# A change to a kernel

A Trainium2 kernel in raw Bass. Each change is traced through the code before it is run; then its result is given, and at the end why.

## The inputs

From the reference program:

~~~python
D_MODEL = 1024
BATCH = 1
SEQ = 512
DEPTH = 2
MIX_WIDTH = D_MODEL
A_HEADS = 6
A_QK_DIM = 32
A_V_DIM = 2 * A_QK_DIM
A_WIDTH = A_HEADS * A_V_DIM
POOL_WINDOWS = (2, 4, 8, 16)
POOL_GROUP_DIM = 64
POOL_GROUPS = len(POOL_WINDOWS)
POOL_WIDTH = POOL_GROUPS * POOL_GROUP_DIM
C_HEADS = 6
C_KV_GROUPS = 2
C_HEADS_PER_GROUP = C_HEADS // C_KV_GROUPS
C_HEAD_DIM = 64
C_WIDTH = C_HEADS * C_HEAD_DIM
C_KV_WIDTH = C_KV_GROUPS * C_HEAD_DIM
CMP_BLOCK = 32
CMP_STRIDE = 16
SEL_BLOCK = 64
N_SEL = 16
WINDOW = 512
N_BRANCH = 3
FORCED_SCORE = 1.0e4
D_FF = 4 * D_MODEL
ROPE_THETA = 10000.0
LN_EPS = 1e-5
RMS_EPS = 1e-6
ALPHA = (2 * DEPTH) ** 0.25
BETA = (8 * DEPTH) ** -0.25
Q_BLOCK = 128
NSA_Q_BLOCK = 64
N_IN = sum(IN_SPLITS)
kernel_name = "hymba_diffattn_pool_nsa_deepnorm"
_drawn_inputs = setup_inputs
def setup_inputs(seed: int = 0) -> dict:
    key = jax.random.key(seed)
    ks = jax.random.split(key, 22)
    def nrm(k, shape, s):
        return jax.random.normal(k, shape, jnp.float32) * s
    return {
        'x': nrm(ks[0], (BATCH, SEQ, D_MODEL), 1.0),
        'w_in': nrm(ks[1], (DEPTH, D_MODEL, N_IN), D_MODEL ** -0.5),
        'lam_q1': nrm(ks[2], (DEPTH, A_QK_DIM), 0.1),
        'lam_k1': nrm(ks[3], (DEPTH, A_QK_DIM), 0.1),
        'lam_q2': nrm(ks[4], (DEPTH, A_QK_DIM), 0.1),
        'lam_k2': nrm(ks[5], (DEPTH, A_QK_DIM), 0.1),
        'subln_g': 1.0 + nrm(ks[6], (DEPTH, A_V_DIM), 0.02),
        'w_pool': nrm(ks[7], (DEPTH, POOL_GROUPS, POOL_GROUP_DIM, POOL_GROUP_DIM), POOL_GROUP_DIM ** -0.5),
        'pool_scale': 1.0 + nrm(ks[8], (DEPTH, POOL_WIDTH), 0.1),
        'cmp_pe_k': nrm(ks[9], (DEPTH, CMP_BLOCK, C_HEAD_DIM), 0.1),
        'cmp_pe_v': nrm(ks[10], (DEPTH, CMP_BLOCK, C_HEAD_DIM), 0.1),
        'w_cmp_k': nrm(ks[11], (DEPTH, CMP_BLOCK, C_HEAD_DIM, C_HEAD_DIM), (CMP_BLOCK * C_HEAD_DIM) ** -0.5),
        'w_cmp_v': nrm(ks[12], (DEPTH, CMP_BLOCK, C_HEAD_DIM, C_HEAD_DIM), (CMP_BLOCK * C_HEAD_DIM) ** -0.5),
        'w_out': nrm(ks[13], (DEPTH, MIX_WIDTH, D_MODEL), BETA * MIX_WIDTH ** -0.5),
        'ln1_g': 1.0 + nrm(ks[14], (DEPTH, D_MODEL), 0.02),
        'ln1_b': nrm(ks[15], (DEPTH, D_MODEL), 0.02),
        'w_up': nrm(ks[16], (DEPTH, D_MODEL, D_FF), D_MODEL ** -0.5),
        'w_down': nrm(ks[17], (DEPTH, D_FF, D_MODEL), BETA * D_FF ** -0.5),
        'ln2_g': 1.0 + nrm(ks[18], (DEPTH, D_MODEL), 0.02),
        'ln2_b': nrm(ks[19], (DEPTH, D_MODEL), 0.02),
    }
def setup_inputs(seed=0):
    import zlib
    import numpy as np
    out = dict(_drawn_inputs(seed))
    spreads = {}
    factors = {'lam_q1': 2.785,
     'lam_k1': 3.65,
     'lam_q2': 4.552,
     'subln_g': 8.0,
     'pool_scale': 2.735,
     'cmp_pe_k': 8.0,
     'cmp_pe_v': 3.469}
    for name, (base, spread) in spreads.items():
        noise = np.random.default_rng([zlib.crc32(name.encode()), seed]).standard_normal(out[name].shape)
        drawn = base * np.exp(spread * noise) if base else spread * noise
        out[name] = __import__('jax').numpy.asarray(drawn.astype(out[name].dtype))
    for name, factor in factors.items():
        out[name] = (out[name] * factor).astype(out[name].dtype)
    return out
~~~

## The kernel

This version passes the check below. Parts that the changes do not touch are left out, as marked.

~~~python
from contextlib import ExitStack
import numpy as np
from concourse import mybir
F32 = mybir.dt.float32
F32R = mybir.dt.float32r
BF16 = mybir.dt.bfloat16
ALU = mybir.AluOpType
ACT = mybir.ActivationFunctionType
AX = mybir.AxisListType
P = 128
SEQ, D, DEPTH = 512, 1024, 2
TT = SEQ // P
KT = D // P
A_HEADS, A_DQ, DV = 6, 32, 64
C_HEADS, HG = 6, 3
N_IN = 2578
GATES = 18
WINDOWS = (2, 4, 8, 16)
N_CMP = 31
ALPHA = (2 * DEPTH) ** 0.25
LN_EPS, RMS_EPS = 1e-5, 1e-6
A_SCALE, C_SCALE = A_DQ ** -0.5, 64 ** -0.5
NEG = -1.0e30
O_VA, O_U, O_QC, O_KCM, O_VCM, O_KSL, O_VSL, O_KWI, O_VWI, O_G = (
    768, 1152, 1408, 1792, 1920, 2048, 2176, 2304, 2432, 2560)
T_QA, T_KA, T_VCM, T_U, T_QC, T_KCM, T_KSL, T_KWI, T_END = 0, 384, 768, 896, 1152, 1536, 1664, 1792, 1920
V_A, V_SL, V_WI, V_END = 0, 384, 512, 640
PIECES = ((0, 768, True, T_QA), (O_VA, 384, False, V_A), (O_U, 256, "boxes", 0),
          (O_QC, 384, "by_half", T_QC),
          (O_KCM, 128, True, T_KCM), (O_VCM, 128, True, T_VCM), (O_KSL, 128, True, T_KSL),
          (O_VSL, 128, False, V_SL), (O_KWI, 128, True, T_KWI), (O_VWI, 128, False, V_WI), (O_G, GATES, None, 0))
Q_KA, Q_VCM, Q_U, Q_QC, Q_KCM, Q_KSL, Q_KWI = 3, 6, 7, 9, 12, 13, 14
TURN_EARLY = ((12, 4), (6, 5), (0, 6), (3, 7)), ((1, 0), (4, 1), (2, 2), (5, 3))
N_MLP = 16
PARAMS = 20
M_POOL, M_C, M_A = 0, 2, 5
MLP = (("up", 0), ("up", 1), ("up", 2), ("up", 3), ("down", 0), ("down", 1), ("up", 4), ("up", 5),
       ("down", 2), ("down", 3), ("up", 6), ("up", 7), ("down", 4), ("down", 5), ("down", 6), ("down", 7))
IN_COLS = (((0, 384),), ((384, 384),), ((O_KCM, 256),), ((O_QC, 384),), ((O_VA, 384),), ((O_KSL, 128), (O_KWI, 128), (O_G, GATES)),
           ((O_U, 256), (O_VSL, 128), (O_VWI, 128)))
IN_CHUNKS = len(IN_COLS)
LAST = IN_CHUNKS - 1
U_IN, U_LAST, U_OUT, U_MLP = 0, 4 * LAST, 4 * IN_CHUNKS, 4 * IN_CHUNKS + 8
UNITS = U_MLP + 4 * N_MLP
RING = 4
TURN_BANK = (4, 0)
PARTS = ((0, 1), (2,), (3,))
BOTH = 6
PAIR = 2 * len(PARTS)
TASKS_A = 3 * PAIR
TILES_C = (((2, 0), (0, 0)), ((2, 1), (0, 1)), ((1, 0), (1, 1)), ((3, 0),), ((3, 1),))
PAIR_C = len(TILES_C)
TASKS = TASKS_A + 3 * PAIR_C
LAST_BANK, P_BANK = 4, 5
LAST_AT = {0: (0, 1), 1: (2,), 2: (3,), 3: (4,), 4: (5,), 5: (6,), 6: (7,), 7: (8,), 8: (9,), 9: (10,), 10: (11,), 11: (12,),
           12: (13, 14), 13: (15,)}
LAST_COPIED = {2: 0, 6: 1, 10: 2, 14: 3}
V_BANK = (7, 4)
OUT_SPLIT = (20, 25, 26, 30)
OUT_LOW = (22, 26, 27, 32)
SIDE = {2: (("compress", 0, 5), ("turn", 9, 6)), 4: (("turn", 10, 5), ("turn", 11, 6)), 6: (("cmp_scores", 0, 5), ("cmp_scores", 1, 6)),
# ... lines 62 to 64 left out
SIDES = sum(len(v) for v in SIDE.values())
SIDE_FIRST = {t: sum(len(SIDE[v]) for v in SIDE if v < t) for t in SIDE}
SIDE_END = {t: SIDE_FIRST[t] + len(SIDE[t]) for t in SIDE}
K_ID, K_BLK = 0, 128
K_ROPE = 256
ROPE_W = 16 + 32 + 16 + 32 + 32 + 64 + 32 + 64
R_CAQ, R_SAQ, R_CAK, R_SAK, R_CCK, R_SCK, R_CCQ, R_SCQ = 0, 16, 48, 64, 96, 128, 192, 224
BAND = P + 16
K_BAND = K_ROPE + TT * ROPE_W
K_FIRST = K_BAND + 4 * BAND
K_CM = K_FIRST + 4 * P
K_CB = K_CM + TT
K_LAM = K_CB + TT * 32
K_HALF = K_LAM + 2 * DEPTH
K_END = K_HALF + 1
K_MASK = K_END
# ... lines 81 to 89 left out
    def table(dim):
        inv = np.float32(1.0) / np.float32(10000.0) ** (np.arange(0, dim, 2, dtype=np.float32) / np.float32(dim))
        ang = np.arange(SEQ, dtype=np.float32)[:, None] * inv[None, :].astype(np.float32)
        c, s = np.cos(ang)[t], np.sin(ang)[t]
        return c, np.concatenate([-s, s], -1)
# ... lines 95 to 113 left out
def task(t):
    if t < TASKS_A:
        tiles = [(i, t % 2) for i in PARTS[t // 2 % len(PARTS)]]
        pair = t // PAIR
    else:
        tiles = TILES_C[(t - TASKS_A) % PAIR_C]
        pair = (t - TASKS_A) // PAIR_C
    by_tile = sorted(tiles)
    return pair, [(by_tile.index((i, m)), i, m, P * (i + 1), P * sum(j + 1 for j, _ in tiles[:a])) for a, (i, m) in enumerate(tiles)]
def both_maps(t):
    tiles = task(t)[1]
    return len(tiles) == 2 and tiles[0][1] == tiles[1][1]
def task_width(t):
    return sum(n for _, _, _, n, _ in task(t)[1])
def turns(t):
    return t >= TASKS_A or t % 2 == 1
def turn_number(t):
    return t // 2 if t < TASKS_A else TASKS_A // 2 + t - TASKS_A
TURNS = turn_number(TASKS)
def pieces(u):
    if u < U_OUT:
        return len(IN_COLS[u // 4])
    return {U_OUT + 1: 2, U_OUT + 2: 3, U_OUT + 5: 2, U_OUT + 6: 3}.get(u, 1)
PER_LAYER = dict(
# ... lines 138 to 140 left out
    in_copied=IN_CHUNKS * TT, roped_a=TT, roped_m=TT, roped_c=TT, last_done=3, roped_k=TT, bank_done=3 * 3,
# ... lines 142 to 150 left out
CHUNKS = [("in", c) for c in range(IN_CHUNKS)] + [("out", 0), ("out", 1)] + list(MLP)
def build(nc, x, w_in, lam_q1, lam_k1, lam_q2, lam_k2, subln_g, w_pool, pool_scale, cmp_pe_k, cmp_pe_v,
          w_cmp_k, w_cmp_v, w_out, ln1_g, ln1_b, w_up, w_down, ln2_g, ln2_b, consts, out):
    ctx = ExitStack()
    with ctx:
        top = [16512]
        def at(name, offset, shape, dt=F32):
            return nc.alloc_sbuf_tensor_at(name, [P] + list(shape), dt, offset=offset)
        def room(nbytes):
            top[0] += nbytes
            return top[0] - nbytes
        def sb(name, shape, dt=F32):
            size = int(np.prod(shape)) * (2 if dt == BF16 else 4)
            return at(name, room((size + 31) // 32 * 32), shape, dt)
# ... lines 165 to 174 left out
        xt_hi, xt_lo = at("xt_hi", ra, [KT, SEQ], F32R), at("xt_lo", ra + 16384, [KT, SEQ], F32R)
# ... lines 176 to 217 left out
        ps = ctx.enter_context(nc.psum_tensor("ps", [P, 8, 512], F32))
        def probs_of(t):
            return probs_a[:, t % 3] if t < TASKS_A else probs[:, t % 2]
        def turned_of(t):
            return (pt_a if t < TASKS_A else p_t)[:, turn_number(t) % 2]
        def x_part(kt):
            return tmp[:, kt % 4 // 2, 256 * (kt % 2):256 * (kt % 2) + 256]
        def kept_of(col):
            if col < T_VCM:
                return proj_a, col
            return (proj_b, col - T_VCM) if col < T_KSL else (proj_k, col - T_KSL)
        def turned_source(q, tt):
            kept, col = kept_of(q * P)
            return kept[:, tt, col:col + P]
        def sem(name):
            return ctx.enter_context(nc.semaphore(name))
        def raw_landed(layer, u):
            before = layer * sum(pieces(v) for v in range(u % RING, UNITS, RING))
            return 16 * (before + sum(pieces(v) for v in range(u % RING, u + 1, RING)))
        def nth(name, layer, n):
            return layer * PER_LAYER[name] + n
# ... lines 239 to 252 left out
        s_unit_used = sem("unit_used")
# ... lines 254 to 263 left out
        s_in_copied = sem("in_copied")
        s_roped_a = sem("roped_a")
# ... lines 266 to 271 left out
        s_turned_act = sem("turned_act")
        s_turned_dve = sem("turned_dve")
# ... lines 274 to 309 left out
        def unit_width(u):
            kind, c = CHUNKS[u // 4]
            return sum(n for _, n in IN_COLS[c]) if kind == "in" else 512
        def unit_of(ring, u):
            return ring[:, u % RING].rearrange("p (k c) -> p k c", k=2)[:, :, 0:unit_width(u)]
# ... lines 315 to 329 left out
        def rotate(tensor_tensor, link, tt, parts):
            base = parts[0][0]
            flat = ktmp[:] if base >= T_KSL else tmp[:].rearrange("p a c -> p (a c)")
            kept, off = kept_of(base)
            off = base - off
            k = K_ROPE + ROPE_W * tt
            for col, heads, dim, _, sc in parts:
                w, half = heads * dim, dim // 2
                xv = kept[:, tt, col - off:col - off + w].rearrange("p (h a d) -> p h a d", a=2, d=half)
                tv = flat[:, col - base:col - base + w].rearrange("p (h a d) -> p h a d", a=2, d=half)
                for a in range(2):
                    s = kc[:, k + sc + a * half:k + sc + (a + 1) * half].unsqueeze(1).to_broadcast([P, heads, half])
                    last = tensor_tensor(tv[:, :, a, :], xv[:, :, 1 - a, :], s, ALU.mult)
            link(last)
            for col, heads, dim, cc, _ in parts:
                w, half = heads * dim, dim // 2
                c = kc[:, k + cc:k + cc + half].unsqueeze(1).to_broadcast([P, 2 * heads, half])
                xf = kept[:, tt, col - off:col - off + w].rearrange("p (h d) -> p h d", d=half)
                last = tensor_tensor(xf, xf, c, ALU.mult)
            link(last)
            total = sum(h * d for _, h, d, _, _ in parts)
            whole = kept[:, tt, base - off:base - off + total]
            return tensor_tensor(whole, whole, flat[:, 0:total], ALU.add)
        @block.sync
        def _(sp):
            sp.dma_start(xres[:, 0, 0:512], x[0, 0:P, 0:512]).then_inc(s_x_in[0], 16)
            def unit(layer, u):
# ... lines 357 to 374 left out
                else:
                    for hh in range(2):
                        r = 640 + 192 * hh
                        sp.dma_start(to[64 * hh:64 * hh + 64], w_out[layer, r:r + 128, cols].rearrange("(k p) c -> p k c", p=64)) \
                            .then_inc(s_raw[u % RING], 16)
            def parameters(layer, first, end):
                loads = []
                for n, a in enumerate((ln1_g, ln1_b, ln2_g, ln2_b)):
# ... lines 383 to 432 left out
        def _(pool):
            chain = [0]
            def link(ins):
                ins.then_inc(s_chain_pool, 1)
                chain[0] += 1
                pool.wait_ge(s_chain_pool, chain[0])
            def split(layer, a, b):
                for u in range(a, b):
                    g = layer * UNITS + u
                    pool.wait_ge(s_hi_ready, nth("hi_ready", layer, u + 1))
                    if g >= RING:
                        pool.wait_ge(s_unit_used, g - RING + 1)
                    nc.gpsimd.tensor_tensor(unit_of(w_lo, u), unit_of(raw, u), unit_of(w_hi, u).bitcast(F32),
                                            ALU.subtract).then_inc(s_lo_ready, 1)
            def rstd_of(layer, ln):
                for tt in range(TT):
                    pool.wait_ge(s_stats, nth("stats", layer, TT * ln + tt + 1))
                    nc.gpsimd.tensor_tensor(rstd[:, tt:tt + 1], mv[:, tt, 1:2], kc[:, K_HALF:K_HALF + 1], ALU.pow) \
                        .then_inc(s_rstd, 1)
# ... lines 452 to 468 left out
            for layer in range(DEPTH):
                split(layer, 4, U_LAST - 2)
                pool.wait_ge(s_const_in, 32)
                pool.wait_ge(s_turned_act, nth("turned_act", layer, 2))
                pool.wait_ge(s_par_ready, nth("par_ready", layer, 1))
                pool.wait_ge(s_value_weights, nth("value_weights", layer, 16))
                link(rows_to_compress(1))
                split(layer, U_LAST - 2, U_LAST)
                link(rows_to_compress(0))
                nc.gpsimd.memset(ktmp[:, 0:1], 0.0).then_inc(s_cmp_rows, 1)
                split(layer, U_LAST, U_OUT)
                def rope_k(tt):
                    pool.wait_ge(s_in_copied, nth("in_copied", layer, TT * (LAST - 1) + tt + 1))
                    rotate(nc.gpsimd.tensor_tensor, link, tt, ((T_KSL, 4, 64, R_CCK, R_SCK),)).then_inc(s_roped_k, 1)
                    pool.wait_ge(s_roped_k, nth("roped_k", layer, tt + 1))
                def over24(a):
                    return cst[:, a, :].rearrange("p (i s) -> p i s", i=TT).unsqueeze(3).to_broadcast([P, TT, 6, 32])
                pool.wait_ge(s_cmp_rows, nth("cmp_rows", layer, 1))
                for tt in range(TT):
                    rope_k(tt)
                pool.wait_ge(s_cmp_max, nth("cmp_max", layer, 1))
                nc.gpsimd.tensor_tensor(cmp_s, cmp_s, over24(0), ALU.subtract).then_inc(s_cmp_shifted, 1)
                pool.wait_ge(s_cmp_factor, nth("cmp_factor", layer, 1))
                nc.gpsimd.tensor_tensor(cmp_s, cmp_s, over24(3), ALU.mult).then_inc(s_cmp_probs, 1)
                split(layer, U_OUT + 4, U_MLP + 2)
# ... lines 494 to 499 left out
        def _(pe):
# ... lines 501 to 521 left out
            def gemm_halves(layer, ln, s, bank):
                up = CHUNKS[s][0] == "up"
                for half in range(2):
                    cols = slice(256 * half, 256 * half + 256)
                    banks = range(4) if up else (2 * half, 2 * half + 1)
                    steps = [(k, banks) for k in range(KT)]
                    if up and half == 0:
                        steps[0:2] = [(0, (0, 1, 2)), (1, (0, 1, 2)), (0, (3,)), (1, (3,))]
                    ready = 0
                    for k, some in steps:
                        u = 4 * s + k // 2
                        if k >= ready:
                            if half == 0 and k % 2 == 0:
                                pe.wait_ge(s_lo_ready, nth("lo_ready", layer, u + 1))
                                pe.wait_ge(s_hi_ready, nth("hi_ready", layer, u + 1))
                            pe.wait_ge(s_xt_ready, nth("xt_ready", layer, 2 * KT * ln + KT * half + k + 1))
                            ready = k + 1
                        for b in some:
                            if up and half == 0 and k == 0:
                                pe.wait_ge(s_out_added, nth("out_added", layer, b + 1))
                            if up:
                                last = products(s, k, b, bank, xt_hi, xt_lo, cols)
                            else:
                                last = products(s, k, b, bank, xt_hi, xt_lo)
                        if half and k % 2:
                            last.then_inc(s_unit_used, 1)
                        if half == 0 and k == 4:
                            turn_half(layer, ln, 1)
            def products(s, k, b, bank, a_hi, a_lo, cols=slice(0, SEQ)):
# ... lines 551 to 562 left out
                return mm(o, a_hi[:, k, c], wl, start=False, stop=end)
            def gemm(layer, s, bank, a_hi, a_lo, ready, units=range(4), by_bank=0, ahead=None, halfway=None, between=None):
                def unit_ready(q):
                    pe.wait_ge(s_lo_ready, nth("lo_ready", layer, 4 * s + q + 1))
                    pe.wait_ge(s_hi_ready, nth("hi_ready", layer, 4 * s + q + 1))
                for q in units:
                    if by_bank and q >= by_bank:
                        break
                    unit_ready(q)
                    for k in (2 * q, 2 * q + 1):
                        ready(k)
                        for b in range(4):
                            last = products(s, k, b, bank, a_hi, a_lo)
                    last.then_inc(s_unit_used, 1)
                    if q == 1 and halfway:
                        halfway()
                if by_bank:
                    for b in range(4):
                        for k in range(2 * by_bank, KT):
                            if b == 0:
                                if k % 2 == 0:
                                    unit_ready(k // 2)
                                ready(k)
                            last = products(s, k, b, bank, a_hi, a_lo)
                            if b == 3 and k % 2:
                                last.then_inc(s_unit_used, 1)
                            if b == 3 and k == 5 and ahead:
                                ahead()
                        if b < 3:
                            last.then_inc(s_bank_done, 1)
                        if b < 2 and between:
                            between(b)
# ... lines 595 to 608 left out
            def scores_of_both(layer, t):
                if t:
                    pe.wait_ge(s_exped, nth("exped", layer, t))
                pair, tiles = task(t)
                masks([ps[:, bank, :] for bank in range(4)], tiles)
                for _, i, _, n, at_ in tiles:
                    for m in range(2):
                        for hh in range(2):
                            r = 32 * (2 * hh + m)
                            last = mm(ps[:, 2 * m + hh, at_:at_ + n], qa[pair][r:r + 32, i * P:n], ka[r:r + 32, pair, 0:n],
                                      start=False, stop=True, skip_group_check=True)
                last.then_inc(s_scores, 2)
# ... lines 621 to 645 left out
            def turn_p(layer, t):
                pe.wait_ge(s_probs, nth("probs", layer, t + 1))
                pe.wait_ge(s_p_copied, nth("p_copied", layer, turn_number(t)))
                if t == 1:
                    pe.wait_ge(s_in_copied, nth("in_copied", layer, TT * LAST))
                if t < TASKS_A and t - 1 in SIDE:
                    pe.wait_ge(s_side_emptied, nth("side_emptied", layer, SIDE_END[t - 1]))
                for hh in range(2):
                    for j in range(task_width(t) // P):
                        last = nc.tensor.transpose(ps[:, P_BANK + hh, j * P:(j + 1) * P], probs_of(t)[:, hh, j * P:(j + 1) * P], ident)
                last.then_inc(s_p_turned, 1)
            def values(layer, t):
# ... lines 658 to 662 left out
                elif t == TASKS_A:
                    pe.wait_ge(s_in_copied, nth("in_copied", layer, TT * IN_CHUNKS))
                    pe.wait_ge(s_oa_squared, nth("oa_squared", layer, 3))
                elif t == TASKS_A + PAIR_C:
# ... lines 667 to 692 left out
            def side(layer, t):
                if SIDE_FIRST[t]:
                    pe.wait_ge(s_side_emptied, nth("side_emptied", layer, SIDE_FIRST[t]))
                for kind, c, bank in SIDE[t]:
                    side_step(layer, kind, c, bank)
            def side_step(layer, kind, c, bank):
# ... lines 699 to 737 left out
                else:
                    pe.wait_ge(s_cmp_probs, nth("cmp_probs", layer, 1))
                    pe.wait_ge(s_in_copied, nth("in_copied", layer, TT * IN_CHUNKS))
                    for i in range(2):
                        for m, rl in ((0, P), (1, 64)):
                            o = 256 * i + 128 * m
                            src = cmp_s[:, 2 * c + i, 4 * m:4 * m + rl // 32, :].rearrange("p s n -> p (s n)")
                            last = nc.tensor.transpose(ps[0:rl, bank, o:o + P], src, ident)
                last.then_inc(s_side_ready, 1)
            def turn_early(layer, n):
                pe.wait_ge(s_roped_a, nth("roped_a", layer, TT))
                if n == 0:
                    pe.wait_ge(s_roped_m, nth("roped_m", layer, TT))
                    pe.wait_ge(s_in_copied, nth("in_copied", layer, 4 * TT))
                else:
                    pe.wait_ge(s_in_copied, nth("in_copied", layer, 5 * TT))
                for q, bank in TURN_EARLY[n]:
                    for tt in range(TT):
                        last = nc.tensor.transpose(ps[:, bank, tt * P:(tt + 1) * P], turned_source(q, tt), ident)
                    last.then_inc(s_turned, 1)
            def last_chunk(layer, n):
                b, q = n // 4, n % 4
                if q == 0:
                    pe.wait_ge(s_in_copied, nth("in_copied", layer, TT * LAST + b if b else TT * (LAST - 1) + 1))
                for k in (2 * q, 2 * q + 1):
                    if b == 0 and k % 2 == 0:
                        pe.wait_ge(s_lo_ready, nth("lo_ready", layer, U_LAST + k // 2 + 1))
                        pe.wait_ge(s_hi_ready, nth("hi_ready", layer, U_LAST + k // 2 + 1))
                    last = products(LAST, k, b, LAST_BANK - b, xt_hi, xt_lo)
                    if b == 3 and k % 2:
                        last.then_inc(s_unit_used, 1)
                    elif k == KT - 1:
                        last.then_inc(s_last_done, 1)
            pe.wait_ge(s_ident_in, 16)
            for layer in range(DEPTH):
                if layer == 0:
                    turn_half(0, 0, 0)
                for k, s in enumerate(range(LAST)):
                    if k >= 2:
                        pe.wait_ge(s_in_copied, nth("in_copied", layer, TT * (k - 1)))
                    if k == 2:
                        pe.wait_ge(s_par_ready, nth("par_ready", layer, 1))
                    if k == LAST - 1:
                        pe.wait_ge(s_turned_act, nth("turned_act", layer, 2))
                        pe.wait_ge(s_turned_dve, nth("turned_dve", layer, 2))
                    def turn_parameters():
                        pe.wait_ge(s_params, nth("params", layer, PER_LAYER["params"]))
                        pe.wait_ge(s_xt_ready, nth("xt_ready", layer, 2 * KT))
                        pe.wait_ge(s_in_copied, nth("in_copied", layer, 1))
                        nc.tensor.transpose(ps[:, 0, 0:32], ln_raw[0:32, :], ident[0:32, 0:32])
                        for n in range(2):
                            last = nc.tensor.transpose(ps[:, 0, 32 + 32 * n:64 + 32 * n], pe_raw[0:32, n, :], ident[0:32, 0:32])
                        last.then_inc(s_par_turned, 1)
                    def first_scores(t):
                        if t == 0:
                            pe.wait_ge(s_masks, 1)
                            pe.wait_ge(s_turned_dve, nth("turned_dve", layer, 4))
                            pe.wait_ge(s_turned_act, nth("turned_act", layer, 4))
                            scores_of_both(layer, 0)
                    if k == 0:
                        gemm_halves(layer, 0, s, 0)
                    else:
                        gemm(layer, s, 4 * (k % 2), xt_hi, xt_lo, lambda kt: None, by_bank=2 if k == LAST - 1 else 0,
                             halfway=(lambda: turn_early(layer, k - 4)) if k >= 4 else turn_parameters if k == 1 else None,
                             between=first_scores if k == LAST - 1 else None)
                def mixed(k):
                    if k == M_POOL:
                        pe.wait_ge(s_pool_mixed, nth("pool_mixed", layer, 2))
                    elif k >= M_A:
                        pe.wait_ge(s_oa_mixed, nth("oa_mixed", layer, k - M_A + 1))
                    elif k >= M_C:
                        pe.wait_ge(s_oc_mixed, nth("oc_mixed", layer, k - M_C + 1))
                def first_of_out(layer, t):
                    pe.wait_ge(s_exped, nth("exped", layer, t + 1))
                    pe.wait_ge(s_lo_ready, nth("lo_ready", layer, U_OUT + 1))
                    pe.wait_ge(s_hi_ready, nth("hi_ready", layer, U_OUT + 1))
                    for k in range(2):
                        mixed(k)
                        for b in (2 * (t % 2), 2 * (t % 2) + 1):
                            last = products(IN_CHUNKS, k, b, 0, mt_hi, mt_lo)
                    if t == TASKS - 1:
                        last.then_inc(s_unit_used, 1)
                def second_of_out(layer, k):
                    pe.wait_ge(s_lo_ready, nth("lo_ready", layer, U_OUT + 2))
                    pe.wait_ge(s_hi_ready, nth("hi_ready", layer, U_OUT + 2))
                    mixed(k)
                    for b in range(4):
                        last = products(IN_CHUNKS, k, b, 0, mt_hi, mt_lo)
                    if k == 3:
                        last.then_inc(s_unit_used, 1)
                for t in range(TASKS):
                    if t < 2 * BOTH - 2 and t % 2:
# ... lines 830 to 851 left out
                for k in range(N_MLP):
# ... lines 853 to 859 left out
                    else:
                        g = c // 2
                        a = (he_hi, he_lo) if g % 2 == 0 else (mt_hi, mt_lo)
                        gemm(layer, IN_CHUNKS + 2 + k, 4 * ((k + 1) % 2), *a,
                             lambda kt: pe.wait_ge(s_hid_ready, nth("hid_ready", layer, 8 * g + kt + 1)), by_bank=0 if k < N_MLP - 1 else 2 if layer < DEPTH - 1 else 1,
                             ahead=(lambda: turn_half(layer + 1, 0, 0)) if layer < DEPTH - 1 else None)
        @block.scalar
        def _(act):
            A = nc.scalar.activation
            done = [0]
            def split_to(layer, end):
                for u in range(done[0], min(end, UNITS)):
                    g = layer * UNITS + u
                    act.wait_ge(s_raw[u % RING], raw_landed(layer, u))
                    if g >= RING:
                        act.wait_ge(s_unit_used, g - RING + 1)
                    A(unit_of(w_hi, u), unit_of(raw, u), ACT.Copy).then_inc(s_hi_ready, 1)
                done[0] = max(done[0], min(end, UNITS))
            def scale_x(layer, ln, half, tiles=range(KT)):
                gi = 2 if ln == 0 else 0
                for kt in tiles:
                    s = 2 * KT * ln + KT * half + kt
                    act.wait_ge(s_xt_turned, nth("xt_turned", layer, KT * ln + 4 * half + kt // 2 + 1))
                    if KT * half + kt >= 4:
                        act.wait_ge(s_xt_ready, nth("xt_ready", layer, s - 3))
                    A(x_part(kt), ps[:, TURN_BANK[ln] + kt // 2, 256 * (kt % 2):256 * (kt % 2) + 256], ACT.Identity,
                      scale=lnp[:, gi, kt:kt + 1], bias=lnp[:, gi + 1, kt:kt + 1]).then_inc(s_xt_scaled, 1)
            def split_and_scale(layer, ln, u):
                split_to(layer, u + (2 if layer or ln else 1))
                scale_x(layer, ln, 0, (0, 1))
                if layer == 0 and ln == 0:
                    split_to(layer, 2)
                scale_x(layer, ln, 0, (2, 3))
                split_to(layer, u + 3)
                scale_x(layer, ln, 0, (4, 5))
                split_to(layer, u + 4)
                scale_x(layer, ln, 0, (6, 7))
                scale_x(layer, ln, 1)
            def copy_in(layer, k, b):
                bank = LAST_BANK if k == LAST else 4 * (k % 2) + b
                at_ = 0
                for c0, wide in IN_COLS[k]:
                    for o, n, turn, to in PIECES:
                        lo, hi = max(o, c0), min(o + n, c0 + wide)
                        if lo >= hi:
                            continue
                        from_ = ps[:, bank, at_ + lo - c0:at_ + hi - c0]
                        to += lo - o
                        if turn is None:
                            last = A(gates[:, b, :], from_, ACT.Exp, scale=-1.0)
                            continue
                        if turn == "boxes":
                            last = A(boxes[:, :, b, :], from_.rearrange("p (c d) -> p c d", c=2), ACT.Copy)
                            continue
                        kept, to = kept_of(to) if turn else (proj_v, to)
                        to = kept[:, b, to:to + hi - lo]
                        if turn == "by_half":
                            to = to.rearrange("p (j g d) -> p g j d", j=HG, g=2)
                            from_ = from_.rearrange("p (g j d) -> p g j d", j=HG, g=2)
                        last = A(to, from_, ACT.Copy)
                    at_ += wide
                last.then_inc(s_in_copied, 1)
            def copy_early(layer, n):
                act.wait_ge(s_turned, nth("turned", layer, n + 1))
                q, bank = TURN_EARLY[n // 4][n % 4]
                to = ka[:, q - Q_KA, :] if q < Q_VCM else kvcm[:, 0 if q == Q_KCM else 1, :]
                A(to, ps[:, bank, :], ACT.Copy).then_inc(s_turned_act, 1)
            act.dma_start(ident, consts[:, K_ID:K_ID + P]).then_inc(s_ident_in, 16)
            act.dma_start(xres[:, 1, 0:512], x[0, P:2 * P, 0:512]).then_inc(s_x_in[1], 16)
            act.dma_start(xres[:, 1, 512:D], x[0, P:2 * P, 512:D]).then_inc(s_x_rest[1], 16)
            act.wait_ge(s_ones, 1)
            A(rstd[:, 0:1], lams[:, 6:7], ACT.Copy)
            for layer in range(DEPTH):
                done[0] = 0
                split_and_scale(layer, 0, 0)
                act.wait_ge(s_const_in, 32)
                for n in range(1, U_LAST - 1):
                    if n == 6:
                        act.wait_ge(s_par_turned, nth("par_turned", layer, 1))
                        A(lnp[:].rearrange("p a k -> p (a k)"), ps[:, 0, 0:32], ACT.Copy)
                        A(pe_t[:].rearrange("p a l -> p (a l)"), ps[:, 0, 32:96], ACT.Copy).then_inc(s_par_ready, 1)
                    split_to(layer, n + RING)
                    if n == 18:
                        copy_early(layer, 0)
                        copy_early(layer, 1)
                        act.wait_ge(s_lam_dot, nth("lam_dot", layer, 1))
                        A(lams[:, 2:4], lams[:, 0:2], ACT.Exp).then_inc(s_lam_exp, 1)
                    if n >= 4 and n % 4 < 2:
                        act.wait_ge(s_unit_used, nth("unit_used", layer, n // 4 * 4))
                        copy_in(layer, n // 4 - 1, 2 * (n % 4))
                        copy_in(layer, n // 4 - 1, 2 * (n % 4) + 1)
                copy_early(layer, 5)
                copy_early(layer, 7)
                def side(t):
                    for n, (kind, c, bank) in enumerate(SIDE[t]):
                        if kind in ("turn", "box", "compress", "cmp_turn") or (kind == "square_sums" and c == 0):
                            act.wait_ge(s_side_ready, nth("side_ready", layer, SIDE_FIRST[t] + n + 1))
                            side_step(kind, c, ps[:, bank, :])
# ... lines 958 to 989 left out
                def copy_p(t):
                    n, turn = task_width(t), turn_number(t)
                    act.wait_ge(s_p_turned, nth("p_turned", layer, turn + 1))
                    if turn >= 2:
                        act.wait_ge(s_pv, nth("pv", layer, turn - 1))
                    A(turned_of(t)[:, :, 0:n], ps[:, P_BANK:P_BANK + 2, 0:n], ACT.Copy).then_inc(s_p_copied, 1)
                def oc_high(pair):
                    act.wait_ge(s_pv, nth("pv", layer, turn_number(TASKS_A + PAIR_C * (pair + 1))))
                    A(mt_hi[:, M_C + pair], ps[:, V_BANK[pair % 2], :], ACT.Copy).then_inc(s_oc_hi, 1)
# ... lines 999 to 1004 left out
                split_to(layer, U_OUT - 1)
                act.wait_ge(s_unit_used, nth("unit_used", layer, U_LAST))
                copy_in(layer, LAST - 1, 3)
                split_to(layer, U_OUT)
                for t in range(TASKS):
# ... lines 1010 to 1019 left out
                    if t in LAST_COPIED:
# ... lines 1021 to 1023 left out
                        else:
                            act.wait_ge(s_unit_used, nth("unit_used", layer, U_OUT))
                        copy_in(layer, LAST, b)
                    if t - 1 in SIDE:
# ... lines 1028 to 1053 left out
                for k in range(N_MLP):
# ... lines 1055 to 1059 left out
                    for b in range(4):
                        split_to(layer, U_MLP + 4 * k + b + RING)
                        if kind == "up":
                            g, f = c // 2, 4 * (c % 2) + b
                            if g >= 2 and f == 0:
                                used = U_MLP + 4 * (MLP.index(("down", 2 * (g - 2) + 1)) + 1)
                                act.wait_ge(s_unit_used, nth("unit_used", layer, used))
                            act.wait_ge(s_mlp_evac, nth("mlp_evac", layer, 4 * (k - 1) + b + 1))
                            A((mt_hi if g % 2 else he_hi)[:, f], tmp[:, f % 2], ACT.Copy).then_inc(s_hid_hi, 1)
        @block.vector
        def _(dve):
            V = nc.vector
            chain = [0]
            def link(ins):
                ins.then_inc(s_chain_dve, 1)
                chain[0] += 1
                dve.wait_ge(s_chain_dve, chain[0])
            def split_x(layer, ln, half, tiles=range(KT)):
                cols = slice(256 * half, 256 * half + 256)
                for kt in tiles:
                    dve.wait_ge(s_xt_scaled, nth("xt_scaled", layer, 2 * KT * ln + KT * half + kt + 1))
                    link(V.tensor_copy(xt_hi[:, kt, cols], x_part(kt)))
                    V.tensor_tensor(xt_lo[:, kt, cols], x_part(kt), xt_hi[:, kt, cols].bitcast(F32), ALU.subtract) \
                        .then_inc(s_xt_ready, 1)
            def low_unit(layer, u):
                g = layer * UNITS + u
                if g:
                    dve.wait_ge(s_lo_ready, nth("lo_ready", layer, u))
                dve.wait_ge(s_hi_ready, nth("hi_ready", layer, u + 1))
                if g >= RING:
                    dve.wait_ge(s_unit_used, g - RING + 1)
                V.tensor_tensor(unit_of(w_lo, u), unit_of(raw, u), unit_of(w_hi, u).bitcast(F32), ALU.subtract) \
                    .then_inc(s_lo_ready, 1)
            def affine_rows(layer, ln):
                dve.wait_ge(s_rows, nth("rows", layer, 32 * (ln + 1)))
                for tt in range(TT):
                    link(V.tensor_tensor(xres[:, tt], xres[:, tt], rows[:, 0], ALU.mult))
                    last = V.tensor_tensor(xres[:, tt], xres[:, tt], rows[:, 1], ALU.add)
                    if ln:
                        last.then_inc(s_out_normed, 1)
                    elif tt == TT - 1:
                        last.then_inc(s_rows_used, 1)
            def half_stats(tt, half):
                return V.bn_stats(bst[:, tt, half, :], xres[:, tt, 512 * half:512 * half + 512])
            def normalise(layer, ln, tt):
                dve.wait_ge(s_rstd, nth("rstd", layer, TT * ln + tt + 1))
                V.tensor_scalar(xres[:, tt], xres[:, tt], mv[:, tt, 0:1], rstd[:, tt:tt + 1], ALU.subtract, ALU.mult) \
                    .then_inc(s_x_normed, 1)
            def finish_rows(layer, ln, add):
# ... lines 1109 to 1111 left out
                def sums_of(tt):
                    if tt < 3:
                        dve.wait_ge(s_bank_done, nth("bank_done", layer, 3 * (ln + 1) + tt + 1))
                    else:
                        dve.wait_ge(s_unit_used, nth("unit_used", layer, UNITS if ln else U_OUT + 8))
                    add(tt)
                    link(half_stats(tt, 1))
                    link(V.bn_aggr(mv[:, tt, :], bst[:, tt].rearrange("p a s -> p (a s)")))
                    V.tensor_scalar(mv[:, tt, 1:2], mv[:, tt, 1:2], LN_EPS, None, ALU.add).then_inc(s_stats, 1)
                def scale_and_shift(tt, parts=1):
                    dve.wait_ge(s_rstd, nth("rstd", layer, TT + tt + 1))
                    dve.wait_ge(s_out_centred, tt + 1)
                    n = D // parts
                    for c in range(0, D, n):
                        xs = xres[:, tt, c:c + n]
                        V.scalar_tensor_tensor(xs, xs, rstd[:, tt:tt + 1], rows[:, 1, c:c + n], ALU.mult, ALU.add).then_inc(s_out_last, 1)
# ... lines 1128 to 1158 left out
            for layer in range(DEPTH):
# ... lines 1160 to 1184 left out
                V.tensor_scalar(subg[:, 1:2], subg[:, 0:1], kc[:, K_LAM + 2 * layer + 1:K_LAM + 2 * layer + 2], None, ALU.mult)
                dve.wait_ge(s_in_copied, nth("in_copied", layer, 2 * TT))
                for tt in range(TT):
                    rotate(V.tensor_tensor, link, tt, ((T_QA, 12, 32, R_CAQ, R_SAQ), (T_KA, 12, 32, R_CAK, R_SAK))).then_inc(s_roped_a, 1)
                    dve.wait_ge(s_roped_a, nth("roped_a", layer, tt + 1))
                dve.wait_ge(s_in_copied, nth("in_copied", layer, 3 * TT))
                for tt in range(TT):
                    rotate(V.tensor_tensor, link, tt, ((T_KCM, 2, 64, R_CCK, R_SCK),)).then_inc(s_roped_m, 1)
                    dve.wait_ge(s_roped_m, nth("roped_m", layer, tt + 1))
                dve.wait_ge(s_in_copied, nth("in_copied", layer, 4 * TT))
                def copy_early(n):
                    q, bank = TURN_EARLY[n // 4][n % 4]
                    dve.wait_ge(s_turned, nth("turned", layer, n + 1))
                    V.tensor_copy(qa[q][:] if q < Q_KA else ka[:, q - Q_KA, :], ps[:, bank, :]).then_inc(s_turned_dve, 1)
                for tt in range(TT):
                    if tt == TT - 1:
                        copy_early(2)
                        copy_early(3)
                    rotate(V.tensor_tensor, link, tt, ((T_QC, 6, 64, R_CCQ, R_SCQ),)).then_inc(s_roped_c, 1)
                    dve.wait_ge(s_roped_c, nth("roped_c", layer, tt + 1))
                dve.wait_ge(s_lam_exp, nth("lam_exp", layer, 1))
# ... lines 1206 to 1209 left out
                def negative_max(t):
                    dve.wait_ge(s_scores, nth("scores", layer, t + 1))
                    b = 2 * (t % 2)
                    tiles = task(t)[1]
                    if both_maps(t):
                        n = tiles[0][3]
                        last = V.tensor_reduce(negmax[:, t % 2], ps[:, b:b + 2, 0:2 * n].rearrange("p h (m n) -> p m h n", m=2),
                                               AX.X, ALU.max, negate=True)
                    else:
                        for a, _, _, n, at_ in tiles:
                            last = V.tensor_reduce(negmax[:, t % 2, a, :], ps[:, b:b + 2, at_:at_ + n], AX.X, ALU.max, negate=True)
                    last.then_inc(s_negmax, 1)
                def side(t):
                    for n, (kind, c, bank) in enumerate(SIDE[t]):
                        if kind in ("cmp_scores", "pool") or (kind == "square_sums" and c):
                            dve.wait_ge(s_side_ready, nth("side_ready", layer, SIDE_FIRST[t] + n + 1))
                            side_step(kind, c, ps[:, bank, :])
# ... lines 1227 to 1270 left out
                def oc_low(pair):
                    dve.wait_ge(s_oc_hi, nth("oc_hi", layer, pair + 1))
                    V.tensor_tensor(mt_lo[:, M_C + pair], ps[:, V_BANK[pair % 2], :], mt_hi[:, M_C + pair].bitcast(F32),
                                    ALU.subtract).then_inc(s_oc_mixed, 1)
                negative_max(0)
                for t in range(TASKS):
# ... lines 1277 to 1297 left out
                    if t == 4:
                        dve.wait_ge(s_in_copied, nth("in_copied", layer, TT * LAST))
                        link(V.tensor_scalar(gates[:], gates[:], 1.0, None, ALU.add))
                        link(V.reciprocal(gates[:], gates[:]))
# ... lines 1302 to 1316 left out
                def oa_low(c):
                    dve.wait_ge(s_oa_hi, nth("oa_hi", layer, c + 1))
                    V.tensor_tensor(mt_lo[:, M_A + c], oa[:, c], mt_hi[:, M_A + c].bitcast(F32), ALU.subtract) \
                        .then_inc(s_oa_mixed, 1)
# ... lines 1321 to 1327 left out
                def add_bank(tt, half, bank, alpha):
                    xs = xres[:, tt, 512 * half:512 * half + 512]
                    if alpha:
                        return V.scalar_tensor_tensor(xs, xs, ALPHA, ps[:, bank + tt, :], ALU.mult, ALU.add)
                    return V.tensor_tensor(xs, xs, ps[:, bank + tt, :], ALU.add)
# ... lines 1333 to 1336 left out
                def add_second(tt):
                    add_bank(tt, 1, 4, True).then_inc(s_out_added, 1)
                    dve.wait_ge(s_out_added, nth("out_added", layer, tt + 1))
# ... lines 1340 to 1350 left out
                        def low(b):
                            f = 4 * (c % 2) + b
                            dve.wait_ge(s_hid_hi, nth("hid_hi", layer, 4 * c + b + 1))
                            V.tensor_tensor(lo[:, f], tmp[:, f % 2], hi[:, f].bitcast(F32), ALU.subtract) \
                                .then_inc(s_hid_ready, 1)
# ... lines 1356 to 1367 left out
                        def add(tt):
                            add_bank(tt, half, bank, g == 0).then_inc(s_mlp_evac, 1)
                            dve.wait_ge(s_mlp_evac, nth("mlp_evac", layer, 4 * k + tt + 1))
# ... lines 1371 to 1377 left out
INPUTS = ("x", "w_in", "lam_q1", "lam_k1", "lam_q2", "lam_k2", "subln_g", "w_pool", "pool_scale", "cmp_pe_k",
          "cmp_pe_v", "w_cmp_k", "w_cmp_v", "w_out", "ln1_g", "ln1_b", "w_up", "w_down", "ln2_g", "ln2_b")
def kernel(**inputs):
# ... lines 1381 to 1384 left out
    for name in INPUTS + ("consts",):
        a = np.ascontiguousarray(shape_constants() if name == "consts" else inputs[name])
        arrays[f"in_{name}"] = a
        args.append(nc.dram_tensor(f"in_{name}", a.shape, mybir.dt.from_np(a.dtype), kind="ExternalInput").ap())
    args.append(nc.dram_tensor("out_x", (1, SEQ, D), F32, kind="ExternalOutput").ap())
# ... lines 1390 to 1393 left out
~~~

## The check

Each version is built for the chip and then run in the instruction-level simulator with its race detector on. The run must end, and the outputs must be finite and agree with the reference within bounds. A version can fail by a data race, a semaphore race, a deadlock, NaN or inf, wrong values, a read of memory that it has not written, or a refusal by the build. The simulator fills memory that was never written with NaN and refuses most reads of bytes that still belong to an earlier tile. The race detector takes semaphore waits and drains, with what follows from them, as order. Queue order serves between TensorE's matmuls and transposes, except in the row-tile case below; on another engine it does not order a compute instruction's write after an earlier compute instruction's read, whatever the distance. It also counts as data races, when nothing orders them, two engines on one PSUM bank and 32-partition quadrant, reads included; two matmuls from different row tiles of one tiling mode into one bank and quadrant; and two Pool instructions in which different Q7 cores both read or both write the same 16 partitions, the cores being counted from each operand's start partition. A wait on an engine's compute instruction covers its earlier compute instructions. Most reads of SBUF or PSUM bytes last written under another tensor's name are refused, padding included.

## Change 1, to the kernel above

~~~diff
--- before.py
+++ after.py
@@ -30,16 +30,17 @@
           (O_KCM, 128, True, T_KCM), (O_VCM, 128, True, T_VCM), (O_KSL, 128, True, T_KSL),
           (O_VSL, 128, False, V_SL), (O_KWI, 128, True, T_KWI), (O_VWI, 128, False, V_WI), (O_G, GATES, None, 0))
 Q_KA, Q_VCM, Q_U, Q_QC, Q_KCM, Q_KSL, Q_KWI = 3, 6, 7, 9, 12, 13, 14
-TURN_EARLY = ((12, 4), (6, 5), (0, 6), (3, 7)), ((1, 0), (4, 1), (2, 2), (5, 3))
+TURN_EARLY = (12, 0), (6, 1), (0, 2), (3, 3), (1, 0), (4, 1), (2, 2), (5, 3)
 N_MLP = 16
 PARAMS = 20
 M_POOL, M_C, M_A = 0, 2, 5
 MLP = (("up", 0), ("up", 1), ("up", 2), ("up", 3), ("down", 0), ("down", 1), ("up", 4), ("up", 5),
        ("down", 2), ("down", 3), ("up", 6), ("up", 7), ("down", 4), ("down", 5), ("down", 6), ("down", 7))
-IN_COLS = (((0, 384),), ((384, 384),), ((O_KCM, 256),), ((O_QC, 384),), ((O_VA, 384),), ((O_KSL, 128), (O_KWI, 128), (O_G, GATES)),
+IN_COLS = (((0, 384),), ((384, 384),), ((O_KCM, 384), (O_KWI, 128)), ((O_QC, 384), (O_G, GATES)), ((O_VA, 384),),
            ((O_U, 256), (O_VSL, 128), (O_VWI, 128)))
 IN_CHUNKS = len(IN_COLS)
 LAST = IN_CHUNKS - 1
+IN_BANK = (0, 4, 0, 4, 4)
 U_IN, U_LAST, U_OUT, U_MLP = 0, 4 * LAST, 4 * IN_CHUNKS, 4 * IN_CHUNKS + 8
 UNITS = U_MLP + 4 * N_MLP
 RING = 4
@@ -478,7 +479,7 @@
                 nc.gpsimd.memset(ktmp[:, 0:1], 0.0).then_inc(s_cmp_rows, 1)
                 split(layer, U_LAST, U_OUT)
                 def rope_k(tt):
-                    pool.wait_ge(s_in_copied, nth("in_copied", layer, TT * (LAST - 1) + tt + 1))
+                    pool.wait_ge(s_in_copied, nth("in_copied", layer, TT * 2 + tt + 1))
                     rotate(nc.gpsimd.tensor_tensor, link, tt, ((T_KSL, 4, 64, R_CCK, R_SCK),)).then_inc(s_roped_k, 1)
                     pool.wait_ge(s_roped_k, nth("roped_k", layer, tt + 1))
                 def over24(a):
@@ -744,14 +745,16 @@
                             src = cmp_s[:, 2 * c + i, 4 * m:4 * m + rl // 32, :].rearrange("p s n -> p (s n)")
                             last = nc.tensor.transpose(ps[0:rl, bank, o:o + P], src, ident)
                 last.then_inc(s_side_ready, 1)
-            def turn_early(layer, n):
-                pe.wait_ge(s_roped_a, nth("roped_a", layer, TT))
-                if n == 0:
+            def turn_early(layer, first, end):
+                if first == 0:
                     pe.wait_ge(s_roped_m, nth("roped_m", layer, TT))
-                    pe.wait_ge(s_in_copied, nth("in_copied", layer, 4 * TT))
+                    pe.wait_ge(s_in_copied, nth("in_copied", layer, 3 * TT))
+                elif first == 2:
+                    pe.wait_ge(s_roped_a, nth("roped_a", layer, TT))
+                    pe.wait_ge(s_turned_act, nth("turned_act", layer, 2))
                 else:
-                    pe.wait_ge(s_in_copied, nth("in_copied", layer, 5 * TT))
-                for q, bank in TURN_EARLY[n]:
+                    pe.wait_ge(s_turned_dve, nth("turned_dve", layer, 2))
+                for q, bank in TURN_EARLY[first:end]:
                     for tt in range(TT):
                         last = nc.tensor.transpose(ps[:, bank, tt * P:(tt + 1) * P], turned_source(q, tt), ident)
                     last.then_inc(s_turned, 1)
@@ -778,8 +781,8 @@
                     if k == 2:
                         pe.wait_ge(s_par_ready, nth("par_ready", layer, 1))
                     if k == LAST - 1:
-                        pe.wait_ge(s_turned_act, nth("turned_act", layer, 2))
-                        pe.wait_ge(s_turned_dve, nth("turned_dve", layer, 2))
+                        turn_early(layer, 2, 6)
+                        pe.wait_ge(s_in_copied, nth("in_copied", layer, TT * k))
                     def turn_parameters():
                         pe.wait_ge(s_params, nth("params", layer, PER_LAYER["params"]))
                         pe.wait_ge(s_xt_ready, nth("xt_ready", layer, 2 * KT))
@@ -797,8 +800,9 @@
                     if k == 0:
                         gemm_halves(layer, 0, s, 0)
                     else:
-                        gemm(layer, s, 4 * (k % 2), xt_hi, xt_lo, lambda kt: None, by_bank=2 if k == LAST - 1 else 0,
-                             halfway=(lambda: turn_early(layer, k - 4)) if k >= 4 else turn_parameters if k == 1 else None,
+                        halves = {LAST - 2: (0, 2), LAST - 1: (6, 8)}
+                        gemm(layer, s, IN_BANK[k], xt_hi, xt_lo, lambda kt: None, by_bank=2 if k == LAST - 1 else 0,
+                             halfway=(lambda: turn_early(layer, *halves[k])) if k in halves else turn_parameters if k == 1 else None,
                              between=first_scores if k == LAST - 1 else None)
                 def mixed(k):
                     if k == M_POOL:
@@ -896,7 +900,7 @@
                 scale_x(layer, ln, 0, (6, 7))
                 scale_x(layer, ln, 1)
             def copy_in(layer, k, b):
-                bank = LAST_BANK if k == LAST else 4 * (k % 2) + b
+                bank = LAST_BANK if k == LAST else IN_BANK[k] + b
                 at_ = 0
                 for c0, wide in IN_COLS[k]:
                     for o, n, turn, to in PIECES:
@@ -921,7 +925,7 @@
                 last.then_inc(s_in_copied, 1)
             def copy_early(layer, n):
                 act.wait_ge(s_turned, nth("turned", layer, n + 1))
-                q, bank = TURN_EARLY[n // 4][n % 4]
+                q, bank = TURN_EARLY[n]
                 to = ka[:, q - Q_KA, :] if q < Q_VCM else kvcm[:, 0 if q == Q_KCM else 1, :]
                 A(to, ps[:, bank, :], ACT.Copy).then_inc(s_turned_act, 1)
             act.dma_start(ident, consts[:, K_ID:K_ID + P]).then_inc(s_ident_in, 16)
@@ -938,13 +942,18 @@
                         act.wait_ge(s_par_turned, nth("par_turned", layer, 1))
                         A(lnp[:].rearrange("p a k -> p (a k)"), ps[:, 0, 0:32], ACT.Copy)
                         A(pe_t[:].rearrange("p a l -> p (a l)"), ps[:, 0, 32:96], ACT.Copy).then_inc(s_par_ready, 1)
+                    if n == U_LAST - 4:
+                        act.wait_ge(s_unit_used, nth("unit_used", layer, n))
+                        for b in range(TT):
+                            copy_in(layer, n // 4 - 1, b)
                     split_to(layer, n + RING)
-                    if n == 18:
+                    if n == 14:
                         copy_early(layer, 0)
                         copy_early(layer, 1)
+                    if n == 18:
                         act.wait_ge(s_lam_dot, nth("lam_dot", layer, 1))
                         A(lams[:, 2:4], lams[:, 0:2], ACT.Exp).then_inc(s_lam_exp, 1)
-                    if n >= 4 and n % 4 < 2:
+                    if 4 <= n < U_LAST - 4 and n % 4 < 2:
                         act.wait_ge(s_unit_used, nth("unit_used", layer, n // 4 * 4))
                         copy_in(layer, n // 4 - 1, 2 * (n % 4))
                         copy_in(layer, n // 4 - 1, 2 * (n % 4) + 1)
@@ -1193,7 +1202,7 @@
                     dve.wait_ge(s_roped_m, nth("roped_m", layer, tt + 1))
                 dve.wait_ge(s_in_copied, nth("in_copied", layer, 4 * TT))
                 def copy_early(n):
-                    q, bank = TURN_EARLY[n // 4][n % 4]
+                    q, bank = TURN_EARLY[n]
                     dve.wait_ge(s_turned, nth("turned", layer, n + 1))
                     V.tensor_copy(qa[q][:] if q < Q_KA else ka[:, q - Q_KA, :], ps[:, bank, :]).then_inc(s_turned_dve, 1)
                 for tt in range(TT):
~~~

### Trace

1. The diff, hunk by hunk.
 - `TURN_EARLY` becomes flat: turns 0 to 7 in banks 0,1,2,3,0,1,2,3.
 - `IN_COLS` goes from 7 chunks to 6, so LAST=5, U_LAST=20, U_OUT=24, UNITS=96. `IN_BANK=(0,4,0,4,4)` is new.
 - Pool `rope_k` waits for `TT * 2 + tt + 1`.
 - PE `turn_early(first, end)` has waits on `s_roped_m`, `s_in_copied`, `s_roped_a`, `s_turned_act` and `s_turned_dve`.
 - The PE loop calls `turn_early(layer, 2, 6)` before chunk 4, then waits for in_copied 16. Halfway calls are (0,2) in chunk 3 and (6,8) in chunk 4.
 - ACT `copy_in` uses `IN_BANK`. Chunk 3 is copied whole at n=16, and `copy_early(0)` and `(1)` move to n=14.
 - DVE `copy_early` indexes the flat tuple.

2. Columns and widths. Chunk 2 is 1792..2176 (KCM, VCM, KSL) plus KWI, 512 wide. Chunk 3 is QC plus gates, 402. Chunk 4 is VA, 384. Chunk 5 is U, VSL, VWI, 512. With chunks 0 and 1 every piece occurs once. `unit_of` slices at most 512, as the MLP units do, and one bank holds 512 fp32. In `copy_in`, O_KSL starts at bank column 256 and KWI at `at_`=384; both go to `proj_k` through `kept_of`. The gates take columns 384:402. `"by_half"` takes only the QC range. Every slice is in range.

3. Counts. `pieces(u)` follows `IN_COLS`, so `raw_landed` adapts. `PER_LAYER` has `in_copied=IN_CHUNKS*TT`=24. The increments are chunks 0..3 in the ACT loop (16), chunk 4 (20) and the last chunk (24). UNITS is a multiple of RING, so slots still line up across layers. The `turned` entry and the loading code in `unit` and `parameters` are partly unprinted, so nothing is concluded from them.

4. The ACT loop is n=1..18. The copies are n=4,5 for chunk 0, 8,9 for chunk 1, 12,13 for chunk 2, and n=16 for chunk 3. The bound `n < U_LAST - 4` stops n=16,17 from copying again. Chunk 4 is left to the later code, whose printed end is `copy_in(layer, LAST - 1, 3)`. Order 0,1,2,3,4 is what the `s_in_copied` waits assume.

5. Does ACT at n=14 deadlock with PE? `split_to(18)` needs for unit 17 `s_unit_used` 14. Unit 13 is q=1 of chunk 3, and `last.then_inc(s_unit_used, 1)` comes before `halfway()`. `copy_early(0)` then waits for turned 1. PE gives it after roped_m 4 and in_copied 12. ACT finished copy 12 at n=13, and of the in_copied counts DVE's roped_m needs only 12. No edge returns to ACT at n=14.

6. n=16 waits for unit_used 16. PE's units 14 and 15 need hi_ready 16, reached by n=12, and lo values from Pool's `split(layer, 4, 18)`, which needs at most unit_used 14. PE finishes chunk 3. ACT then copies chunk 3, reaching in_copied 16, before `split_to(20)`. At n=17, unit 20 needs unit_used 17, which PE posts at q=0 of chunk 4. PE gets there after `turn_early(2,6)` (roped_a, turned_act 2 from n=14) and in_copied 16. At n=18, unit 21 needs unit_used 18, posted before the halfway call. This part runs forward.

7. Pool after unit 17 waits for turned_act 2, par_ready and value_weights. The first two come at n=14 and n=6. Its units 18 and 19 follow `rows_to_compress(1)`; PE needs them only after the halfway call in chunk 4, and turned_act 2 does not depend on them. When the value-weight DMA is issued is not printed.

8. Halfway in chunk 4 needs turned_dve 2. DVE reaches `copy_early(2)` and `(3)` after in_copied 16 and three roped_c rotations; those turns were posted before chunk 4 began. DVE's later `s_lam_exp` comes from ACT at n=18, which needs only unit_used 18. So `first_scores`' turned_dve 4 and turned_act 4 can be met: ACT's copies 5 and 7 follow the loop with no wait on the bank results of chunk 4. DVE's other two copies are in an unprinted stretch.

9. PSUM, bank by bank. Banks 0..3 hold chunk 2 until in_copied 12, and `turn_early(0,2)` waits for `3 * TT` before writing banks 0 and 1. Turns 2,3 write banks 2,3, covered by the same wait. Turns 4,5 rewrite banks 0,1 after `s_turned_act` 2, that is after ACT read turns 0 and 1. Turns 6,7 rewrite banks 2,3 after `s_turned_dve` 2, that is after DVE read turns 2 and 3. Scores write banks 0..3 after all eight copies. Each reuse has its reader's completion in front.

10. Banks 4..7. Chunk 1 is copied before chunk 3 by PE's k=3 wait for in_copied 8. Chunk 3 (banks 4..7) is followed by chunk 4 in the same banks. Does chunk 4 overwrite unread chunk 3? The generic wait at k=4 is only 12, but the added `nth("in_copied", layer, TT * k)` is 16 and stands before `gemm`. ACT reads banks 4..7 while PE turns into 0..3, which are other banks. The last chunk waits for 17 on its first bank, after chunk 4's bank 4 is copied.

11. Turn sources. Turn 0 is q=12 (KCM, rotated, roped_m); turn 1 is q=6 (VCM), covered by in_copied 12. Turns 2..7 read Q and K of branch A after `roped_a` 4, and the halves call for 6 and 7 comes later on the same engine. QC is not among them; DVE's rotation still waits for `4 * TT`, now exactly chunk 3.

12. Moved readers. VA is now copied last but one, at 17..20. Does PE read `proj_v` earlier? The first turned probabilities are task 1, and `turn_p` there waits for `TT * LAST`=20, so values that use them follow that wait. KSL and KWI are both in chunk 2, so `rope_k`'s wait 8+tt+1 covers row tile tt. Gates are read by DVE after 20, although written by 16.

13. Earlier writes. `proj_k` and `gates` are now filled in chunks 2 and 3. For layer 1, ACT is behind PE's chunks of that layer, hence behind the whole of layer 0's mixing. Whether `proj_k` shares bytes with another buffer is in unprinted allocations, so no fault is shown there.

14. Operands: `copy_in` and the turns keep their engines, dtypes and start partition 0; the new 512-wide chunk is as wide as the last one already was. ACT reads PSUM and writes SBUF, as the skill allows.

15. Weighing: no printed line gives a race or a cycle. The riskiest new access is chunk 4's product into banks 4..7 straight after chunk 3, closed by `pe.wait_ge(s_in_copied, nth("in_copied", layer, TT * k))`; next is the reuse of banks 0..3 for turns 4..7, closed by the turned_act and turned_dve waits. What remains is unprinted load order and aliasing. The forecast is a pass.

Verdict before the run: it passes the check (chance of passing: 80 in 100).

### Result

The version passed the check. It also gave the right result on a Trainium2 chip.

## Why change 1 passed

A near version deadlocked:

~~~text
DeadlockException: Deadlock detected!
simulate(): machine quiescent with 22 timeline(s) still parked — deadlock:
  core 0 I-10749: parked on SemWait { wait: SyncWait { sync_type: semaphore, id: 132, ant_name: Some("in_copied"), wait_mode: sem_ge_imm, wait_value: Some(16), wait_reg: None }, receive_overhead_ns: 7 }
  core 0 I-1832: parked on SemWait { wait: SyncWait { sync_type: semaphore, id: 132, ant_name: Some("in_copied"), wait_mode: sem_ge_imm, wait_value: Some(16), wait_reg: None }, receive_overhead_ns: 12 }
[cut]
~~~

From that version to this one:

~~~diff
--- before.py
+++ after.py
@@ -943,4 +943,8 @@
                         A(lnp[:].rearrange("p a k -> p (a k)"), ps[:, 0, 0:32], ACT.Copy)
                         A(pe_t[:].rearrange("p a l -> p (a l)"), ps[:, 0, 32:96], ACT.Copy).then_inc(s_par_ready, 1)
+                    if n == U_LAST - 4:
+                        act.wait_ge(s_unit_used, nth("unit_used", layer, n))
+                        for b in range(TT):
+                            copy_in(layer, n // 4 - 1, b)
                     split_to(layer, n + RING)
                     if n == 14:
@@ -950,5 +954,5 @@
                         act.wait_ge(s_lam_dot, nth("lam_dot", layer, 1))
                         A(lams[:, 2:4], lams[:, 0:2], ACT.Exp).then_inc(s_lam_exp, 1)
-                    if n >= 4 and n % 4 < 2:
+                    if 4 <= n < U_LAST - 4 and n % 4 < 2:
                         act.wait_ge(s_unit_used, nth("unit_used", layer, n // 4 * 4))
                         copy_in(layer, n // 4 - 1, 2 * (n % 4))
~~~

The easiest place to break was the join of chunks 3 and 4. `IN_BANK=(0,4,0,4,4)` puts both in banks 4 to 7, so PE stands at `pe.wait_ge(s_in_copied, nth("in_copied", layer, TT * k))`, value 16, before any product of chunk 4. ACT must therefore finish all four copies of chunk 3 without needing anything from chunk 4.

The new block at `n == U_LAST - 4` (n=16) does this. It waits for `unit_used` 16, complete at the end of chunk 3, and copies all four tiles before `split_to(layer, n + RING)`.

The near version copied two tiles at n=16, reaching 14, and the other two at n=17 after `split_to(21)`. Unit 20 there needs `unit_used` 17, which PE posts only after q=0 of chunk 4. PE waited for 16 and ACT for 17: a cycle. The message shows two waits on `in_copied` at 16. They are likely PE and DVE's `4 * TT` wait; the lines for ACT are cut.

The rule comes from the code: ACT rewrites a `w_hi` slot only once `s_unit_used` has reached `g - RING + 1`, and both engines work through their waits in order. The pass and the chip result cover this version; no chip run of the near version is shown.

The trace in hindsight. Step 6 decided it: chunk 3 is copied "before `split_to(20)`", and `unit_used` 17 comes only from q=0 of chunk 4. It did not spell out the cycle that a later copy would close, and step 15 ranked the bank overwrite first instead.

Step 8 is false in "needs only unit_used 18": at n=18 ACT also waits for `s_lam_dot`, whose producer is not printed.

Steps 3, 7, 8 and 13 left unprinted parts open: the loads and `turned` count, the time of the value-weight DMA, DVE's other two copies, and aliasing of `proj_k`. The pass shows that none of these broke the simulated run.

To carry over. When two successive matmul chunks are put in the same PSUM banks and the second waits for the first's evacuation, check that the evacuating engine has no wait, such as a ring-slot wait, ahead of its last copy that only the second chunk can meet.
